# A change to a kernel

A Trainium2 kernel in raw Bass. Each change is traced through the code before it is run; then its result is given, and at the end why.

## The inputs

From the reference program:

~~~python
D_MODEL = 1024
BATCH = 1
SEQ = 1024
DEPTH = 2
CHUNK = 64
N_META = 16
Q_BLOCK = 128
A_HEADS = 4
A_DH = 64
A_DV = 2 * A_DH
A_QK = A_HEADS * 2 * A_DH
A_W = A_HEADS * A_DV
B_HEADS = 8
B_DH = 64
B_W = B_HEADS * B_DH
EVEN_W = A_W + B_W
EVEN_SPLITS = (A_QK, A_QK, A_W, A_W, B_W, B_W, B_W, B_W)
EVEN_IN = 2 * A_QK + 2 * A_W + 4 * B_W
C_HEADS = 8
C_NOPE = 128
C_ROPE = 64
C_DV = 128
C_QK = C_NOPE + C_ROPE
Q_LORA = 512
KV_LORA = 256
C_W = C_HEADS * C_DV
ODD_SPLITS = (Q_LORA, KV_LORA, C_ROPE, C_W)
ODD_IN = Q_LORA + KV_LORA + C_ROPE + C_W
ROPE_THETA = 10000.0
LN_EPS = 1e-5
RMS_EPS = 1e-6
ALPHA = (2.0 * DEPTH) ** 0.25
BETA = (8.0 * DEPTH) ** -0.25
N_EVEN = (DEPTH + 1) // 2
N_ODD = DEPTH // 2
kernel_name = "hybrid_diff_stickbreak_mla_streaming"
_drawn_inputs = setup_inputs
def setup_inputs(seed: int = 0) -> dict:
    key = jax.random.key(seed)
    k = jax.random.split(key, 18)
    n = jax.random.normal
    f32 = jnp.float32
    return {
        "x": n(k[0], (BATCH, SEQ, D_MODEL), f32),
        "meta": n(k[1], (N_META, D_MODEL), f32),
        "ln_g": 1.0 + 0.02 * n(k[2], (DEPTH, D_MODEL), f32),
        "ln_b": 0.02 * n(k[3], (DEPTH, D_MODEL), f32),
        "ev_w_in": n(k[4], (N_EVEN, D_MODEL, EVEN_IN), f32) * D_MODEL ** -0.5,
        "ev_w_out": n(k[5], (N_EVEN, EVEN_W, D_MODEL), f32) * (EVEN_W ** -0.5 * BETA),
        "ev_lam_q1": 0.1 * n(k[6], (N_EVEN, A_DH), f32),
        "ev_lam_k1": 0.1 * n(k[7], (N_EVEN, A_DH), f32),
        "ev_lam_q2": 0.1 * n(k[8], (N_EVEN, A_DH), f32),
        "ev_lam_k2": 0.1 * n(k[9], (N_EVEN, A_DH), f32),
        "ev_subln": 1.0 + 0.02 * n(k[10], (N_EVEN, A_DV), f32),
        "od_w_in": n(k[11], (N_ODD, D_MODEL, ODD_IN), f32) * D_MODEL ** -0.5,
        "od_q_norm": 1.0 + 0.02 * n(k[12], (N_ODD, Q_LORA), f32),
        "od_w_uq": n(k[13], (N_ODD, Q_LORA, C_HEADS * C_QK), f32) * Q_LORA ** -0.5,
        "od_kv_norm": 1.0 + 0.02 * n(k[14], (N_ODD, KV_LORA), f32),
        "od_w_ukv": n(k[15], (N_ODD, KV_LORA, C_HEADS * (C_NOPE + C_DV)), f32) * KV_LORA ** -0.5,
        "od_w_out": n(k[16], (N_ODD, C_W, D_MODEL), f32) * (C_W ** -0.5 * BETA),
    }
def setup_inputs(seed=0):
    import zlib
    import numpy as np
    out = dict(_drawn_inputs(seed))
    spreads = {}
    factors = {'meta': 4.227,
     'ev_lam_q1': 64.0,
     'ev_lam_k1': 6.28,
     'ev_lam_q2': 4.479,
     'ev_lam_k2': 8.0,
     'ev_subln': 8.0,
     'od_q_norm': 8.0,
     'od_w_uq': 2.98,
     'od_kv_norm': 8.0}
    for name, (base, spread) in spreads.items():
        noise = np.random.default_rng([zlib.crc32(name.encode()), seed]).standard_normal(out[name].shape)
        drawn = base * np.exp(spread * noise) if base else spread * noise
        out[name] = jnp.asarray(drawn.astype(out[name].dtype))
    for name, factor in factors.items():
        out[name] = (out[name] * factor).astype(out[name].dtype)
    return out
~~~

## The kernel

This version passes the check below. Parts that the changes do not touch are left out, as marked.

~~~python
import concourse.bass as bass
from concourse import mybir
from collections import namedtuple
from contextlib import ExitStack
import math
import numpy as np
F32 = mybir.dt.float32
F32R = mybir.dt.float32r
BF16 = mybir.dt.bfloat16
F16 = mybir.dt.float16
ALU = mybir.AluOpType
ACT = mybir.ActivationFunctionType
AX_X = mybir.AxisListType.X
META, SEQ, D = 16, 1024, 1024
TOK = META + SEQ
KD = D // 128
# ... lines 17 to 19 left out
NB = SEQ // 128
A_UNITS, B_UNITS, HEADS = 4, 4, 8
UNITS = A_UNITS + B_UNITS
DH = 64
SCALE64 = DH ** -0.5
SLOPES = [2.0 ** (-8.0 * (h + 1) / A_UNITS) for h in range(A_UNITS)]
# ... lines 26 to 31 left out
NRING = 3
SCORE_BANKS = ((2, 3), (2, 3, 4))
TURN_BANKS = ((4, 5, 6), (5, 6), (5, 6))
META_Q = NB
# ... lines 36 to 44 left out
def query_cols(i):
    return (0, META) if i == META_Q else (META + 128 * i, 128)
# ... lines 47 to 56 left out
KT_OF = {"q0": KD, "k0": KD, "v0": KD, "g0": KD, "cq": KD, "ckv": KD, "kpe": KD, "g1": KD,
# ... lines 58 to 62 left out
def make_groups():
# ... lines 64 to 69 left out
    for u in range(HEADS):
        groups += [(1, "C", u, 0, b) for b in pairs]
    for g, group in enumerate(groups):
        tsteps += [(g, i, slot) for slot, i in enumerate(group[4])]
# ... lines 74 to 81 stand in the diff
    return [g for g in range(len(GROUPS)) if GROUPS[g][0] == layer and GROUPS[g][2] == u]
def chunk_of(i):
    q0, _ = query_cols(i)
    return next(c for c, (c0, w) in enumerate(CHUNKS) if q0 + 128 <= c0 + w)
# ... lines 86 to 114 left out
PROJ = BEFORE[0] + WITHIN[0] + BEFORE[1] + WITHIN[1]
TILES = [[s[1:3] for s in BEFORE[n] + WITHIN[n] if s[1] not in NORMS and s[3] == 0] for n in range(2)]
O_STEPS = [("O", 0, b) for b in [META_Q] + list(range(NB))] + [("O", 1, b) for b in range(NB)]
O_AT = {s: n for n, s in enumerate(O_STEPS)}
WEIGHTS = TILES[0] + [("wo0", k) for k in range(KD)] + [("y", n) for n in range(NB + 1)] \
    + TILES[1] + [("wo1", k) for k in range(KD)] + [("y", n) for n in range(NB + 1, 2 * NB + 1)]
# ... lines 121 to 127 stand in the diff
        self.free = dict.fromkeys(RANK, 0)
        self.order = {e: [] for e in RANK}
        self.banks = banks
    def put(self, engine, line, step, ns, after=(), tail=0):
        self.lines.setdefault((engine, line), []).append((step, ns, [k for k in after if k], tail))
# ... lines 133 to 140 left out
    def run(self):
        while True:
            best = None
            for engine in RANK:
                heads = []
                for rank, line in enumerate(RANK[engine]):
                    steps = self.lines.get((engine, line))
                    at = self.begins(engine, line, steps[0][2]) if steps else None
                    if at is not None:
                        heads.append((at, rank, line))
                if heads:
                    first = min(heads)[0] + NEAR[engine]
                    at, rank, line = min((h for h in heads if h[0] <= first), key=lambda h: h[1])
# ... lines 154 to 157 left out
            at, engine, line = best
            step, ns, _, tail = self.lines[engine, line].pop(0)
# ... lines 160 to 170 left out
def weave(layer):
    L = Lines(len(TURN_BANKS[layer]))
# ... lines 173 to 177 left out
    t0 = s_steps[0][1]
    def last_score(u, c):
        c0, w = CHUNKS[c]
# ... lines 181 to 184 left out
    def made(t):
        return P_OWNER[t], ("C", t)
    def emptied(g):
        return ("pe", ("T", g - 2, len(turns_of(GROUPS[g - 2][4])) - 1)) if g - 2 >= groups[0] else None
    def evacuated(s):
        return ("dve", s) if s in within else None
    for n, s in enumerate(s_steps):
        _, t, m, c = s
        g, i, slot = TSTEPS[t]
        _, kind, u, head, _ = GROUPS[g]
        chunks = score_chunks(i)
        w = chunks[c][1]
        after = [freed(s_steps[n - len(banks)])] if n >= len(banks) else []
        if m == 0 and c == 0 and head == 0:
            cq = chunk_of(i)
            copied = ("P", "qr", u - u % 2, cq) if layer else ("P", "q0", u, cq)
            after += [("pool", copied)] if copied in within else []
            after += [evacuated(("P", "qn", u, cq))] if layer else []
# ... lines 203 to 209 stand in the diff
                  + [made(t - 4)] * (kind == "C" and c == 0 and t - 4 >= t0), 90)
        if c == len(chunks) - 1 and kind != "B":
            L.put("dve", "M", ("M", t, m), 210 if c else 90, [("dve", s)], 90)
            n_all = keys_of(i)
# ... lines 214 to 217 left out
        if c == len(chunks) - 1 and m == maps_of(kind) - 1:
            n_all = keys_of(i)
            if kind == "A":
                L.put("dve", "C", ("C", t), 1.4 * n_all + 800, [("act", ("E", t, 1)), emptied(g)], 90)
            elif kind == "C":
# ... lines 223 to 232 stand in the diff
        turns = turns_of(blocks)
        for k, tiles in enumerate(turns):
            n, cols = 0, 0
            wide = META if blocks == [META_Q] else 256
# ... lines 237 to 246 left out
            L.put("pe", "X", x, (2 if kind == "B" else 3) * 0.46 * cols + 20 * n,
                  [("dve", ("T", g, k)), ("dve", ("Y", g - 1)) if k == 0 and g > groups[0] else None], 170)
            ring.append(x)
        y = ("Y", g)
# ... lines 251 to 267 stand in the diff
            L.put("sp", "F", ("L", u + 1), 65, [("dve", y)], 4500)
    n0 = WEIGHT_AT[TILES[layer][-1]] + 1
    first_w = WEIGHT_AT[next(s[1:3] for s in within if s[1] not in NORMS and s[3] == 0)]
    first_split = first_w + 1 - layer
    def weight(n):
        kind, u = WEIGHTS[n]
        i = STATIONARY.index((kind, u)) if (kind, u) in STATIONARY else None
        slot_of = STATIONARY[i - 2] if i is not None else None
        end = ("P", *slot_of, 2) if slot_of and slot_of[0] != "y" else within[-1]
        done = [("pe", end)] if end in within else []
        if kind in ("wo0", "wo1"):
# ... lines 279 to 285 stand in the diff
        L.put("pool", "W", ("W", n), 430 * kt, ([("sp", ("LW", n))] if n >= first_w + 2 else []) + done, 70)
    for n in range(first_split, n0 + KD + 2):
        weight(n)
    turn = {s: n for n, s in enumerate(within)}
    for s in within:
        _, kind, u, c = s
        c0, w = CHUNKS[c]
        before = [evacuated(within[turn[s] - 2])] if turn[s] >= 2 else []
        ready = []
# ... lines 295 to 297 left out
        else:
            if c == 0:
                ready = [("pool", ("W", WEIGHT_AT[kind, u]))] if WEIGHT_AT[kind, u] >= first_split else []
# ... lines 301 to 309 left out
                      (before + ready if j == 0 else []) + (end if j == steps - 1 else []), 170)
        a, d = {"k0": (700, 870), "q0": (700, 870), "g0": (360, 440), "g1": (360, 440), "rms0": (460, 2750),
                "kn": (360, 440), "qn": (360, 440), "qr": (1450, 2700)}.get(kind, (0, 440))
# ... lines 313 to 319 stand in the diff
        L.put("dve", "P", s, d, [("pe" if kind in NO_HI else "act", s)], 90)
        if kind in ("q0", "qr"):
            L.put("pool", "Q", s, 1400, [("dve", s)], 70)
# ... lines 323 to 331 stand in the diff
    order = {e: [] for e in RANK}
    def every(step, *engines):
        for e in engines or order:
# ... lines 335 to 342 left out
    for layer in range(2):
# ... lines 344 to 361 left out
ORDER = make_orders()
PTURN = {s: n for n, s in enumerate(PROJ)}
N_CONSTS = 7
SLOT = {s: n % 2 for n, s in enumerate(STATIONARY)}
TURN_BEFORE, TURN_BANK = {}, {}
# ... lines 367 to 405 left out
T_TURN, RING, _t, _r = {}, {}, 0, 0
for _s in ORDER["pe"]:
    if _s[0] == "VT":
        T_TURN[_s] = _t
        _t += 1
    if _s[0] == "T":
        T_TURN[_s[1], _s[2]] = _t
# ... lines 413 to 419 left out
for _s in sorted(T_TURN, key=T_TURN.get):
    _layer = _s[1] if _s[0] == "VT" else 2 if isinstance(_s[0], tuple) else GROUPS[_s[0]][0]
    _b = TURN_BANKS[_layer][len(T_BANK) % len(TURN_BANKS[_layer])]
    T_BEFORE.append(_had.get(_b))
# ... lines 424 to 434 stand in the diff
def square_used(k):
    n_cq = QL_T * len(CHUNKS)
    kind, nt, c, j = ("ncq", QL_T, *divmod(k, QL_T)) if k < n_cq else ("nckv", KVL_T, *divmod(k - n_cq, KVL_T))
    if j == nt - 1:
        return "proj_done", PTURN[("P", kind, 0, c)] + 1
    before = c * (nt - 1) + (0 if kind == "ncq" else len(CHUNKS) * (QL_T - 1))
# ... lines 441 to 443 left out
def last_turn(kind, u):
    return PTURN[("P", kind, u, len(CHUNKS) - 1)]
def trunk_kernel(nc, ht, x, meta, w0, wo0, w1, wuq_n, wuq_r, wukv, wo1, lng, lnb, lam, subln,
                 qnorm, kvnorm, dist, masks, eyeb, rope, out):
    yd = nc.dram_tensor("y_scratch", (2, UNITS, 128, TOK), F32, kind="Internal").ap()
    gd = nc.dram_tensor("gate_scratch", (HEADS, 128, TOK), F32, kind="Internal").ap()
    hd = nc.dram_tensor("h1_scratch", (SEQ, D), F32, kind="Internal").ap()
    ctx = ExitStack()
    with ctx:
        def sem(name):
            return ctx.enter_context(nc.semaphore(name))
        def sb(name, shape, dt, where=ctx):
            return where.enter_context(nc.sbuf_tensor(name, shape, dt))
# ... lines 457 to 463 left out
        stat = sb("stat", [128, 4, 16], F32)
# ... lines 465 to 469 left out
        st = ExitStack()
        kst = sb("kst", [128, 2, 2, TOK], F32R, st)
        qst = sb("qst", [128, 2, 2, TOK], F32R, st)
        vt = sb("vt", [128, TOK], F32, st)
        gate = sb("gate", [128, TOK], F32, st)
# ... lines 475 to 480 stand in the diff
        st2.close()
        vtok = sb("vtok", [128, 2, 2, 9, 128], F32R, st)
        ring = sb("ring", [128, NRING, 2, 512], F32R, st)
        tb = sb("tb", [128, 2, 2, TOK], F32, st)
        pb = sb("pb", [128, 2, 2, TOK], F32, st)
        st.close()
        st = ExitStack()
# ... lines 488 to 498 left out
        st = ExitStack()
# ... lines 500 to 507 left out
        pb1 = sb("pb1", [128, 2, 2, TOK], F32, st)
# ... lines 509 to 513 left out
        st = ExitStack()
# ... lines 515 to 518 left out
        bank = [ctx.enter_context(nc.psum_tensor(f"bank{n}", [128, 512], F32)) for n in range(8)]
        PO = bank[7]
        lat = {"ncq": (0, QL_T, 1), "nckv": (QL_T, KVL_T, 1 + QL_T)}
        L0T = dict(ring=ring, pb=pb, vtok=vtok, vt=vt, gate=gate, ot=ot)
        L1T = dict(ring=ring1, pb=pb1, vtok=vtok1, vt=vt1, gate=gate1, ot=ot1)
        def bufs(layer):
# ... lines 525 to 531 stand in the diff
            act_step dve_step pool_step""".split()
        S = {n: sem(n) for n in names}
        def out_bank(n, half):
            return bank[2 * ((n + 1) % 2) + half]
        def slot(name, n):
            return S[f"{name}_{n % 2}"]
        def arrived(eng, name, n):
            eng.wait_ge(slot(name, n), 16 * (n // 2 + 1))
# ... lines 540 to 572 left out
        def group_cols(g):
            blocks = GROUPS[g][4]
            return (0, META) if blocks == [META_Q] else (META + 128 * blocks[0], 256)
        @block.sync
        def _(sp):
            def weights(upto):
                while issued[0] <= min(upto, len(WEIGHTS) - 1):
# ... lines 580 to 592 left out
                    else:
                        dst, src = wraw[:, n % 2, 0:KT_OF[kind] * 128], w_src(kind, u)
# ... lines 595 to 609 left out
            for s in ORDER["sp"]:
                if s[0] == "LW":
                    weights(s[1])
                if s[0] == "P":
                    if s == ("P", "cq", 0, 0):
                        sp.wait_ge(S["tr_lo"], T_TURN[("O", 0, NB - 1), 1] + 1)
                        all_arrived(sp, "h_stored", NB)
                        sp.dma_start(ropet[:, :, :], rope).then_inc(S["rope_in"], 16)
                    if s[1] == "g1" and s[3] == len(CHUNKS) - 1:
                        sp.wait_ge(S["proj_evac"], PTURN[s] + 1)
                        sp.dma_start(gd[s[2]], gtmp[:, s[2] % 2, :]).then_inc(slot("g_stored", s[2]), 16)
                if s in STORE_AT:
                    if s[0] == "F":
                        u = s[1]
                        sp.wait_ge(S["unit_done"], u + 1)
                        dst, src = yd[0, u], ot[:, :]
# ... lines 626 to 634 stand in the diff
                        all_arrived(sp, "g_stored", HEADS)
                    else:
                        sp.wait_ge(S["o_evac"], unit_groups(1, s[1] - 1)[-1] + 1)
                    sp.dma_start(gate1[:, :], gd[s[1]]).then_inc(S["g_loaded"], 16)
                if s[0] == "O" and O_AT[s] in (0, NB + 1):
                    layer = s[1]
                    all_arrived(sp, "y_stored", STORE_AT["Y", unit_groups(layer, UNITS - 1)[-1]] + 1)
                    g_, b_ = (lngb1 if layer else lngb)[:, 0, :], (lngb1 if layer else lngb)[:, 1, :]
                    sp.dma_start(g_, lng[layer:layer + 1, :].to_broadcast([128, D])).then_inc(S["lnp_in"], 16)
                    sp.dma_start(b_, lnb[layer:layer + 1, :].to_broadcast([128, D])).then_inc(S["lnp_in"], 16)
# ... lines 645 to 659 left out
        def _(pool):
            step = [0]
            def tick(ins):
                step[0] += 1
                ins.then_inc(S["pool_step"], 1)
                return step[0]
# ... lines 666 to 673 left out
                pool.wait_ge(S["pool_step"], tick(nc.gpsimd.tensor_scalar(hi, raw, 1.0, 1.0, ALU.mult, ALU.mult)))
                return nc.gpsimd.tensor_tensor(lo, raw, lo_hi(hi), ALU.subtract)
            def split_weights(upto):
                while split_[0] <= min(upto, len(WEIGHTS) - 1):
# ... lines 678 to 684 left out
                    else:
                        kt, i = KT_OF.get(kind, KD), STATIONARY.index((kind, u))
                        if i >= 2:
# ... lines 688 to 690 left out
                            else:
                                pool.wait_ge(S["proj_done"], last_turn(*before) + 1)
# ... lines 693 to 695 left out
            def copy_queries(s):
                _, kind, u, c = s
                c0, w = CHUNKS[c]
                cc = slice(c0, c0 + w)
                pool.wait_ge(S["proj_evac"], PTURN[s] + 1)
# ... lines 701 to 706 stand in the diff
                    ins = nc.gpsimd.tensor_scalar(q[b:b + 64, m, :, cc], lo_hi(q[a:a + 64, m, :, cc]), 1.0, 1.0,
                                                  ALU.mult, ALU.mult)
                    if m == 0:
# ... lines 710 to 716 stand in the diff
                if s[0] == "W":
                    split_weights(s[1])
                if s[0] == "P" and s[1] in ("q0", "qr"):
                    copy_queries(s)
                if s[0] == "P" and s[1] in LATENTS:
                    (t0, nt, _), (c0, w) = lat[s[1]], CHUNKS[s[3]]
# ... lines 723 to 741 stand in the diff
                    n = O_AT[s]
                    split_weights(WEIGHT_AT["y", n] + 2)
                    rs = res1 if layer else res
# ... lines 745 to 747 left out
                    nc.gpsimd.tensor_tensor(rs[0:rows, n % 2, :], rs[0:rows, n % 2, :], lg[0:rows, 1, :],
                                            ALU.add).then_inc(S["h_ready"], 1)
        def p_ready(eng, t):
            eng.wait_ge(S["p_ready_" + P_OWNER[t]], P_COUNT[t])
        def p_free(eng, g):
            if g >= 2:
                eng.wait_ge(S["tr_done"], LAST_T[g - 2] + 1)
        def turn_extent(g, k):
            blocks = GROUPS[g][4]
# ... lines 757 to 762 left out
        def v_parts(s, part):
            _, layer, u, k = s
# ... lines 765 to 773 left out
        def _(act):
# ... lines 775 to 780 left out
            def evacuate(s):
                _, kind, u, c = s
# ... lines 783 to 788 left out
                if kind in ("ncq", "nckv"):
                    t0, nt, _ = lat[kind]
                    if c == 0:
                        act.wait_ge(S["proj_evac"], last_turn(*(("cq", QL_T - 1) if kind == "ncq" else ("ckv", KVL_T - 1))) + 1)
                        act.wait_ge(S["proj_evac"], last_turn("kpe", 0) + 1)
                    for j in range(nt):
# ... lines 795 to 798 left out
                        A(lsq[:, k % 2, 0:w], lraw[:, t0 + j, cc], ACT.Square).then_inc(S["lat_sq"], 1)
# ... lines 800 to 805 left out
                        ins = A(qst[0:64, m, 0, cc], src[64 * m:64 * m + 64, 0:w], ACT.Copy, scale=q_scale(u))
                elif kind == "g0":
                    if c == 0 and u >= 1:
# ... lines 809 to 815 stand in the diff
                        arrived(act, "g_stored", u - 2)
                    ins = A(gtmp[:, u % 2, cc], src[:, 0:w], ACT.Sigmoid)
                elif kind == "rms0":
# ... lines 819 to 821 left out
                elif kind in ("kpe", "qr"):
                    if turn >= 1:
                        act.wait_ge(S["proj_evac"], turn)
# ... lines 825 to 832 left out
            def turned_v(s):
                _, layer, u, k = s
                if k == 0 and u >= 2:
                    g = unit_groups(layer, u - 2)[-1]
                    act.wait_ge(S["pv_done"], RING[g, len(turns_of(GROUPS[g][4])) - 1] + 1)
                act.wait_ge(S["tr_done"], T_TURN[s] + 1)
# ... lines 839 to 841 left out
            def sigmoids(t, c):
                g, i, slot = TSTEPS[t]
                if GROUPS[g][1] != "B":
# ... lines 845 to 857 stand in the diff
                if kind == "B":
                    return
                n = keys_of(i)
# ... lines 861 to 866 left out
                act.wait_ge(S["max_ready"], STATS_DONE[t, m])
                if kind == "A":
                    A(tb[0:rows, t % 2, m, 0:n], tb[0:rows, t % 2, m, 0:n], ACT.Exp, bias=st_(6 + m, 7 + m),
                      scale=SLOPES[u], accum_out=st_(8 + m, 9 + m)).then_inc(S["exp_done"], 1)
                    return
                for c, (c0, w) in enumerate(score_chunks(i)):
                    b = S_CHUNK[t, 0, c]
                    A(pb1[:, g % 2, slot, c0:c0 + w], bank[S_BANK[b]][:, 0:w], ACT.Exp, bias=st_(6, 7),
                      scale=SCALE192, accum_out=st_(8 + c, 9 + c)).then_inc(S["s_free_act"], 1)
# ... lines 876 to 883 left out
            def output(g):
                _, kind, _, _, blocks = GROUPS[g]
# ... lines 886 to 903 left out
            def store_block(s):
# ... lines 905 to 909 left out
                dst = out if layer else hd
                act.dma_start(dst[128 * b:128 * b + 128, :], (res1 if layer else res)[:, n % 2, :])\
                    .then_inc(slot("h_stored", NB * layer + b), 16)
            def turned_h(s):
                b = s[2]
                c0, w = query_cols(b)
                for k in range(2):
                    t = T_TURN[s, k]
                    act.wait_ge(S["tr_done"], t + 1)
# ... lines 919 to 924 left out
            last = None
            for s in ORDER["act"]:
# ... lines 927 to 937 left out
                    output(s[1])
                elif s[0] == "SQ":
# ... lines 940 to 945 stand in the diff
                    if last is not None:
                        store_block(last)
                        if s[1] == 0:
                            turned_h(last)
                    last = s
                elif s[0] == "OT":
                    store_block(last)
                    turned_h(last)
                    last = None
            store_block(last)
        @block.vector
        def _(dve):
            V = nc.vector
            step = [0]
            def then(ins):
                step[0] += 1
                ins.then_inc(S["dve_step"], 1)
                dve.wait_ge(S["dve_step"], step[0])
            def constants():
                dve.wait_ge(S["consts"], 16 * N_CONSTS)
                for j in range(2):
                    then(V.tensor_tensor_reduce(out=lamv[:, 2 * j, :], in0=lamv[:, 2 * j, :], in1=lamv[:, 2 * j + 1, :],
                                                scale=1.0, scalar=0.0, op0=ALU.mult, op1=ALU.add,
# ... lines 969 to 987 left out
            def evacuate(s):
# ... lines 989 to 997 left out
                if kind == "k0":
                    for m in range(2):
                        ins = V.tensor_tensor(kst[64:128, u % 2, m, cc], src[64 * m:64 * m + 64, 0:w],
                                              lo_hi(kst[0:64, u % 2, m, cc]), ALU.subtract)
                elif kind == "q0":
                    for m in range(2):
                        ins = V.scalar_tensor_tensor(
# ... lines 1005 to 1007 left out
                    ins = V.tensor_copy((vt1 if kind == "vn" else vt)[:, cc], src[:, 0:w])
                elif kind == "g0":
                    ins = V.tensor_tensor(gate[:, cc], src[:, 0:w], gate[:, cc], ALU.mult)
                elif kind == "g1":
                    ins = V.tensor_tensor(gtmp[:, u % 2, cc], src[:, 0:w], gtmp[:, u % 2, cc], ALU.mult)
# ... lines 1013 to 1043 left out
                elif kind == "qn":
                    ins = V.tensor_tensor(qh[:, 1, cc], src[:, 0:w], lo_hi(qh[:, 0, cc]), ALU.subtract)
                ins.then_inc(S["proj_evac"], 1)
            def turned_v(s):
                dve.wait_ge(S["tr_hi"], T_TURN[s] + 1)
                for dst, hi, src in v_parts(s, 1):
                    ins = V.tensor_tensor(dst, src, lo_hi(hi), ALU.subtract)
# ... lines 1051 to 1075 left out
            def maxima(t, m):
# ... lines 1077 to 1089 left out
                if n > 1:
                    mx = st_(3 * m, 3 * m + n)
                    V.tensor_tensor_reduce(out=mx, in0=mx, in1=mx, scale=-0.5 * factor, scalar=3.0e38, op0=ALU.add,
                                           op1=ALU.min, accum_out=nm).then_inc(S["max_ready"], 1)
                else:
                    V.tensor_scalar(nm, mx, -factor, None, ALU.mult).then_inc(S["max_ready"], 1)
            def weights(t):
                g, i, slot = TSTEPS[t]
                layer, kind, u, head, _ = GROUPS[g]
# ... lines 1099 to 1101 left out
                P = bufs(layer)["pb"][0:rows, g % 2, slot, :]
# ... lines 1103 to 1105 left out
                if kind == "A":
                    dve.wait_ge(S["exp_done"], MAPS_DONE[t, 1])
                    then(V.reciprocal(st_(12, 14), st_(8, 10)))
                    V.tensor_scalar(P[:, 0:n], tb[0:rows, t % 2, 0, 0:n], st_(12, 13), None, ALU.mult)
                    then(V.tensor_scalar(st_(14, 15), st_(13, 14), small[0:rows, 59:60], None, ALU.mult))
                    V.scalar_tensor_tensor(out=P[:, 0:n], in0=tb[0:rows, t % 2, 1, 0:n], scalar=st_(14, 15), in1=P[:, 0:n],
# ... lines 1112 to 1126 stand in the diff
                    if len(chunks) > 1:
                        then(V.reduce_sum(st_(12, 13), st_(8, 8 + len(chunks)), AX_X))
                        V.reciprocal(st_(13, 14), st_(12, 13)).then_inc(S["inverted"], 1)
                    else:
                        V.reciprocal(st_(13, 14), st_(8, 9)).then_inc(S["inverted"], 1)
            def turned_weights(g, k):
# ... lines 1133 to 1136 left out
                V.tensor_tensor(R[0:rows, r % NRING, 1, 0:w], bank[T_BANK[t]][0:rows, 0:w],
                                lo_hi(R[0:rows, r % NRING, 0, 0:w]), ALU.subtract).then_inc(S["tr_lo"], 1)
            def output(g):
                layer, kind, u, head, blocks = GROUPS[g]
                B = bufs(layer)
                c0, w = group_cols(g)
                O = B["ot"]
                if kind == "A":
                    if u >= 1 and g == unit_groups(0, u)[0]:
                        arrived(dve, "y_stored", STORE_AT["F", u - 1])
# ... lines 1147 to 1162 stand in the diff
                    V.tensor_tensor(O[:, c0:c0 + w], PO[:, 0:w], gate1[:, c0:c0 + w], ALU.mult).then_inc(S["o_evac"], 1)
            def gated(s):
                u = s[1]
                dve.wait_ge(S["proj_evac"], last_turn("rms0", u) + 1)
                V.tensor_tensor(ot[:, :], ot[:, :], gate[:, :], ALU.mult).then_inc(S["unit_done"], 1)
            def norm_block(s):
                _, layer, b = s
# ... lines 1170 to 1175 left out
                if n - (NB + 1) * layer >= 2:
# ... lines 1177 to 1179 left out
                    if layer == 0:
                        dve.wait_ge(S["tr_done"], T_TURN[before, 1] + 1)
                for half in range(2):
                    hs = slice(512 * half, 512 * half + 512)
                    ins = V.scalar_tensor_tensor(out=rs[0:rows, n % 2, hs], in0=xr[0:rows, n % 2, hs], scalar=ALPHA,
# ... lines 1185 to 1238 left out
        def _(pe):
            mm = nc.tensor.matmul
            def project(s):
# ... lines 1242 to 1257 left out
                for k in range(kt):
                    if turn < len(CHUNKS) and k % (KD // 2) == 0:
                        pe.wait_ge(S["x_split"], 2 * turn + k // (KD // 2) + 1)
                    for a, b in ((0, 0), (0, 1), (1, 0)):
                        last = k == kt - 1 and a == 1
# ... lines 1263 to 1268 left out
            def norm_sum(s):
                _, kind, u, c = s
                turn = PTURN[s]
                c0, w = CHUNKS[c]
                if TURN_BEFORE[s] is not None:
                    pe.wait_ge(S["proj_evac"], TURN_BEFORE[s] + 1)
                dst = bank[TURN_BANK[s]][:, 0:w]
# ... lines 1276 to 1278 left out
                else:
                    _, nt, _ = lat[kind]
# ... lines 1281 to 1286 left out
                ins.then_inc(S["proj_done"], 1)
            def turn_v(s):
                _, layer, u, k = s
# ... lines 1290 to 1297 stand in the diff
                for j, tile in enumerate(V_TILES[k]):
                    c0, _ = (0, META) if tile == 0 else (META + 128 * (tile - 1), 128)
                    ins = nc.tensor.transpose(bank[T_BANK[t]][:, 128 * j:128 * j + 128], v[:, c0:c0 + 128], eye[:, :])
                ins.then_inc(S["tr_done"], 1)
            def scores(t, m, c):
                g, i, slot = TSTEPS[t]
                layer, kind, u, head, _ = GROUPS[g]
                q0, rows = query_cols(i)
                chunks = score_chunks(i)
                c0, w = chunks[c]
                if m == 0 and c == 0 and head == 0:
                    cq = chunk_of(i)
                    if layer:
                        pe.wait_ge(S["proj_evac"], PTURN["P", "qn", u, cq] + 1)
                    pe.wait_ge(S["q_copied"], Q_COPY["P", "qr" if layer else "q0", u - u % 2 if layer else u, cq])
# ... lines 1313 to 1315 left out
                dst = bank[S_BANK[b]][:, 0:w]
# ... lines 1317 to 1501 left out
~~~

## The check

Each version is built for the chip and then run in the instruction-level simulator with its race detector on. The run must end, and the outputs must be finite and agree with the reference within bounds. A version can fail by a data race, a semaphore race, a deadlock, NaN or inf, wrong values, a read of memory that it has not written, or a refusal by the build. The simulator fills memory that was never written with NaN and refuses most reads of bytes that still belong to an earlier tile. The race detector takes semaphore waits and drains, with what follows from them, as order. Queue order serves between TensorE's matmuls and transposes, except in the row-tile case below; on another engine it does not order a compute instruction's write after an earlier compute instruction's read, whatever the distance. It also counts as data races, when nothing orders them, two engines on one PSUM bank and 32-partition quadrant, reads included; two matmuls from different row tiles of one tiling mode into one bank and quadrant; and two Pool instructions in which different Q7 cores both read or both write the same 16 partitions, the cores being counted from each operand's start partition. A wait on an engine's compute instruction covers its earlier compute instructions. Most reads of SBUF or PSUM bytes last written under another tensor's name are refused, padding included.

## Change 1, to the kernel above

~~~diff
--- before.py
+++ after.py
@@ -74,8 +74,9 @@
     return groups, tsteps
 GROUPS, TSTEPS = make_groups()
 GROUP_STEPS = {g: [t for t in range(len(TSTEPS)) if TSTEPS[t][0] == g] for g in range(len(GROUPS))}
-P_OWNER = ["pool" if GROUPS[g][1] == "C" or GROUPS[g][1] == "B" and slot == 0 and i != META_Q and GROUPS[g][2] < UNITS - 1 else "dve"
+P_OWNER = ["pool" if GROUPS[g][1] == "C" else "dve"
            for g, i, slot in TSTEPS]
+FIRST_B = min(t for t in range(len(TSTEPS)) if GROUPS[TSTEPS[t][0]][1] == "B")
 def kind_of(t):
     return GROUPS[TSTEPS[t][0]][1]
 def unit_groups(layer, u):
@@ -121,7 +122,7 @@
 WEIGHT_AT = {s: n for n, s in enumerate(WEIGHTS)}
 STATIONARY = [s for s in WEIGHTS if s[0] not in ("wo0", "wo1")]
 NEAR = {"pe": 0, "act": 0, "dve": 0, "pool": 0, "sp": 0}
-RANK = {"pe": "SXTVp", "act": "TSEYQP", "dve": "PTSMCYF", "pool": "CQW", "sp": "FL"}
+RANK = {"pe": "SXTVp", "act": "TSEYQP", "dve": "PTSMCYF", "pool": "CDGQW", "sp": "FL"}
 class Lines:
     def __init__(self, banks):
         self.lines, self.ended, self.turns, self.turned = {}, {}, [], {}
@@ -203,7 +204,7 @@
         masked = c == len(chunks) - 1 and not (i == META_Q and kind == "A")
         L.put("pe", "S", s, pe_ns(w) * (5 if layer else 2) + 57 * masked, after, 170)
         if kind == "B":
-            L.put("act", "S", s, 2 * (0.87 * w + 60), [("pe", s)] + [made(t - 2)] * (c == 0 and t - 2 >= t0), 100)
+            L.put("act", "S", s, 0.87 * w + 60, [("pe", s)] + [made(max(t - 4, FIRST_B - 1))] * (c == 0), 100)
         else:
             L.put("dve", "S", s, 1.06 * w + 150 * (kind == "A") + 70,
                   [("pe", s)] + [made(t - 2)] * (kind == "A" and m == 0 and c == 0 and t - 2 >= t0)
@@ -223,10 +224,7 @@
                 L.put("dve", "C", ("C", t), 260, [("act", ("E", t, 0))], 90)
                 L.put("pool", "C", ("C", t), 0.84 * n_all + 184, [("dve", ("C", t))], 70)
             else:
-                own = P_OWNER[t] == "dve"
-                L.put("dve", "C", ("C", t), 2.45 * n_all + 80 + (1.3 * n_all + 130) * own, [("act", s), emptied(g)], 90)
-                if not own:
-                    L.put("pool", "C", ("C", t), 2.3 * n_all + 200, [("dve", ("C", t))], 70)
+                L.put("dve", "C", ("C", t), 2.45 * n_all + 50, [("act", s), emptied(g)], 90)
     ring = []
     for g in groups:
         _, kind, u, head, blocks = GROUPS[g]
@@ -251,17 +249,19 @@
         over = ("dve", ("Y", g - 1)) if g > groups[0] else None
         if kind == "B":
             L.put("act", "Y", y, 300, [("pe", ring[-1]), over], 100)
-            L.put("dve", "Y", y, 870, [("act", y), evacuated(("P", "g0", u, min(chunk_of(i) for i in blocks))),
-                                       evacuated(("P", "g0", u, max(chunk_of(i) for i in blocks))),
-                                       ("sp", ("F", A_UNITS - 1)) if u == A_UNITS else None], 90)
-            L.put("sp", "F", y, 65, [("dve", y)], 2500)
+            L.put("dve", "Y", y, 600, [("act", y), ("sp", ("F", A_UNITS - 1)) if u == A_UNITS else None], 90)
+            if head:
+                L.put("pool", "G", y, 700, [("dve", y), evacuated(("P", "g0", u, min(chunk_of(i) for i in blocks))),
+                                            evacuated(("P", "g0", u, max(chunk_of(i) for i in blocks)))], 70)
+                L.put("sp", "F", y, 65, [("pool", y)], 2500)
         elif kind == "C":
             L.put("dve", "Y", y, 330, [("pe", ring[-1]), ("sp", ("L", u)) if u else None], 90)
             L.put("sp", "F", y, 65, [("dve", y)], 2500)
         else:
             L.put("dve", "Y", y, 330, [("pe", ring[-1]), ("sp", ("F", u - 1)) if u else None], 90)
         if kind == "A" and g == unit_groups(0, u)[-1]:
-            L.put("act", "Q", ("SQ", u), 1070, [("dve", y), evacuated(("P", "rms0", u - 1, 2))], 100)
+            L.put("act", "Q", ("SQ", u), 1070, [("dve", y), evacuated(("P", "rms0", u - 1, 2)),
+                                                ("pe", ("VT", 0, A_UNITS, 2)) if u == A_UNITS - 1 else None], 100)
             L.put("dve", "F", ("F", u), 1200, [("dve", ("P", "rms0", u, 2)), ("dve", ("P", "g0", u, 2))], 90)
             L.put("sp", "F", ("F", u), 65, [("dve", ("F", u))], 4500)
         if kind == "C" and g == unit_groups(1, u)[-1] and u + 1 < HEADS:
@@ -279,7 +279,7 @@
             done = [("pe", within[-1])]
         stored = []
         if kind == "y":
-            stored = [("sp", ("Y", g)) for g in unit_groups(layer, UNITS - 1) if GROUPS[g][4] == [0, 1]]
+            stored = [("sp", ("Y", unit_groups(layer, UNITS - 1)[1 if layer else 3]))]
         if n >= first_w + 2:
             L.put("sp", "L", ("LW", n), 65, ([("pool", ("W", n - 2))] if n - 2 >= first_split else []) + stored, 4500)
         kt = KT_OF.get(kind, KD)
@@ -313,7 +313,7 @@
         if kind not in NO_HI:
             wait = []
             if kind == "g0" and c == 0 and u >= 1:
-                wait = [("dve", ("F", u - 1)) if u - 1 < A_UNITS else ("dve", ("Y", unit_groups(0, u - 1)[-1]))]
+                wait = [("dve", ("F", u - 1)) if u - 1 < A_UNITS else ("pool", ("Y", unit_groups(0, u - 1)[-1]))]
             if kind == "qr" and turn[s]:
                 wait = [evacuated(within[turn[s] - 1])]
             L.put("act", "P", s, a, [("pe", s)] + wait, 100)
@@ -323,9 +323,14 @@
         if kind in ("v0", "vn") and c == 2:
             old = unit_groups(layer, u - 2)[-1] if u >= 2 else None
             gone = ("pe", ("X", old, len(turns_of(GROUPS[old][4])) - 1)) if old is not None else None
+            ready = ("dve", s)
+            if layer == 0 and u >= A_UNITS:
+                free = ("dve", ("P", "rms0", u - 2, 2)) if u < A_UNITS + 2 else None
+                L.put("pool", "D", ("D", u), 2900, [ready, free, ("pe", ("VT", 0, u - 1, 2))], 70)
+                ready = ("pool", ("D", u))
             for k in range(3):
                 v = ("VT", layer, u, k)
-                L.put("pe", "V", v, 330, [("dve", s)], 170)
+                L.put("pe", "V", v, 330, [ready], 170)
                 L.put_turned(v, ("act", "T", v, 430, [("pe", v), gone], 100), ("dve", "T", v, 480, [("act", v)], 90))
     return L
 def make_orders():
@@ -424,11 +429,12 @@
     _had[_b] = len(T_BANK)
     T_BANK.append(_b)
 B_GROUPS = [g for g in range(len(GROUPS)) if GROUPS[g][1] == "B"]
+GATED = {g: n + 1 for n, g in enumerate(g for g in B_GROUPS if GROUPS[g][3] == 1)}
 P_COUNT = [P_OWNER[:t + 1].count(P_OWNER[t]) for t in range(len(TSTEPS))]
 FIRST_C = min(t for t in range(len(TSTEPS)) if GROUPS[TSTEPS[t][0]][1] == "C")
 LAST_T = {g: T_TURN[g, len(turns_of(GROUPS[g][4])) - 1] for g in range(len(GROUPS))}
 V_TILES = [[0, 1, 2], [3, 4, 5], [6, 7, 8]]
-STORES = [s for s in ORDER["dve"] if s[0] == "F" or (s[0] == "Y" and GROUPS[s[1]][1] != "A")]
+STORES = [s for s in ORDER["sp"] if s[0] in ("F", "Y")]
 STORE_AT = {s: n for n, s in enumerate(STORES)}
 def square_at(kind, c, j):
     return QL_T * c + j if kind == "ncq" else QL_T * len(CHUNKS) + KVL_T * c + j
@@ -475,6 +481,7 @@
         ot = sb("ot", [128, TOK], F32, st)
         sq = sb("sq", [128, TOK], F32, st)
         otmp = sb("otmp", [64, 256], F32, st)
+        vlast = sb("vlast", [64, 2, 2, NB + 1], F32, st)
         distt = sb("distt", [128, TOK], F16, st)
         st2 = ExitStack()
         xin = sb("xin", [128, KD, TOK], F32, st2)
@@ -525,7 +532,7 @@
             return L1T if layer else L0T
         names = """consts const_pool x_in_0 x_in_1 x_in_2 x_in_3 x_in_4 x_in_5 x_hi x_split
             w_raw_0 w_raw_1 w_ready proj_done proj_hi proj_evac q_copied lat_sq lsq_used lat_split
-            s_done s_free_dve s_free_act max_ready exp_done scanned inverted p_ready_dve p_ready_pool
+            s_done s_free_dve s_free_act max_ready exp_done inverted v_stepped y_gated p_ready_dve p_ready_pool
             tr_done tr_hi tr_lo pv_done o_tmp o_evac sq_done unit_done y_stored_0 y_stored_1
             g_stored_0 g_stored_1 g_loaded lam_exp rope_in lnp_in res_in_0 res_in_1
             y_done y_evac ln_stats ln_mid ln_rstd ln_norm ln_scaled h_ready h_stored_0 h_stored_1
@@ -626,9 +633,11 @@
                     else:
                         layer, kind, u, head, _ = GROUPS[s[1]]
                         c0, w = group_cols(s[1])
-                        rows = slice(DH * head, DH * head + DH) if kind == "B" else slice(0, 128)
-                        sp.wait_ge(S["o_evac"], s[1] + 1)
-                        dst, src = yd[layer, u, rows, c0:c0 + w], bufs(layer)["ot"][rows, c0:c0 + w]
+                        if kind == "B":
+                            sp.wait_ge(S["y_gated"], GATED[s[1]])
+                        else:
+                            sp.wait_ge(S["o_evac"], s[1] + 1)
+                        dst, src = yd[layer, u, :, c0:c0 + w], bufs(layer)["ot"][:, c0:c0 + w]
                     sp.dma_start(dst, src).then_inc(slot("y_stored", STORE_AT[s]), 16)
                 if s[0] == "L":
                     if s[1] == 0:
@@ -701,6 +710,8 @@
                 pool.wait_ge(S["w_ready"], split_[0])
                 if weighted[0]:
                     pool.wait_ge(S["p_ready_pool"], weighted[0])
+                if gated[0]:
+                    pool.wait_ge(S["y_gated"], gated[0])
                 q = qst if kind == "q0" else qpe
                 for m in range(2):
                     a, b = (0, 64) if kind == "q0" or m == 0 else (64, 0)
@@ -710,7 +721,34 @@
                         pool.wait_ge(S["pool_step"], tick(ins))
                 ins.then_inc(S["q_copied"], 1)
                 pool.wait_ge(S["q_copied"], Q_COPY[s])
+            def step_values(u):
+                pool.wait_ge(S["proj_evac"], last_turn("v0", u) + 1)
+                if u < A_UNITS + 2:
+                    pool.wait_ge(S["proj_evac"], last_turn("rms0", u - 2) + 1)
+                pool.wait_ge(S["tr_done"], T_TURN["VT", 0, u - 1, 2] + 1)
+                if u > A_UNITS + 1:
+                    pool.wait_ge(S["o_evac"], unit_groups(0, u - 2)[-1] + 1)
+                nc.gpsimd.tensor_scalar(sq[:, 0:1], vt[:, 0:1], -1.0, 1.0, ALU.mult, ALU.mult)
+                pool.wait_ge(S["pool_step"], tick(
+                    nc.gpsimd.tensor_tensor(sq[:, 1:TOK], vt[:, 0:TOK - 1], vt[:, 1:TOK], ALU.subtract)))
+                for h in range(2):
+                    ins = nc.gpsimd.tensor_scalar(vlast[:, u % 2, h, :], vt[DH * h:DH * h + DH, META - 1:TOK:128],
+                                                  1.0, 1.0, ALU.mult, ALU.mult)
+                    if h == 0:
+                        pool.wait_ge(S["pool_step"], tick(ins))
+                ins.then_inc(S["v_stepped"], 1)
+                pool.wait_ge(S["v_stepped"], u - A_UNITS + 1)
+            def gate_group(g):
+                _, _, u, _, blocks = GROUPS[g]
+                c0, w = group_cols(g)
+                for i in blocks:
+                    pool.wait_ge(S["proj_evac"], PTURN["P", "g0", u, chunk_of(i)] + 1)
+                pool.wait_ge(S["o_evac"], g + 1)
+                nc.gpsimd.tensor_tensor(ot[:, c0:c0 + w], ot[:, c0:c0 + w], gate[:, c0:c0 + w], ALU.mult)\
+                    .then_inc(S["y_gated"], 1)
+                gated[0] = GATED[g]
             split_ = [0]
+            gated = [0]
             weighted = [0]
             split_weights(0)
             for s in ORDER["pool"]:
@@ -723,19 +761,18 @@
                     tiles, cc = slice(t0, t0 + nt), slice(c0, c0 + w)
                     pool.wait_ge(S["proj_evac"], PTURN[s] + 1)
                     split(big[:, 0, tiles, cc], big[:, 1, tiles, cc], lraw[:, tiles, cc]).then_inc(S["lat_split"], 1)
+                if s[0] == "D":
+                    step_values(s[1])
+                if s[0] == "Y":
+                    gate_group(s[1])
                 if s[0] == "C" and P_OWNER[s[1]] == "pool":
                     t = s[1]
                     g, i, slot_ = TSTEPS[t]
                     n = keys_of(i)
-                    if GROUPS[g][1] == "C":
-                        pool.wait_ge(S["inverted"], t - FIRST_C + 1)
-                        nc.gpsimd.tensor_scalar(pb1[:, g % 2, slot_, 0:n], pb1[:, g % 2, slot_, 0:n],
-                                                stat[:, t % 4, 13:14], 1.0, ALU.mult, ALU.mult)\
-                            .then_inc(S["p_ready_pool"], 1)
-                    else:
-                        pool.wait_ge(S["scanned"], P_COUNT[t])
-                        nc.gpsimd.tensor_tensor(pb[:, g % 2, slot_, 0:n], pb[:, g % 2, slot_, 0:n],
-                                                tb[:, t % 2, 1, 0:n], ALU.mult).then_inc(S["p_ready_pool"], 1)
+                    pool.wait_ge(S["inverted"], t - FIRST_C + 1)
+                    nc.gpsimd.tensor_scalar(pb1[:, g % 2, slot_, 0:n], pb1[:, g % 2, slot_, 0:n],
+                                            stat[:, t % 4, 13:14], 1.0, ALU.mult, ALU.mult)\
+                        .then_inc(S["p_ready_pool"], 1)
                     weighted[0] = P_COUNT[t]
                 if s[0] == "O":
                     layer, b = s[1], s[2]
@@ -809,7 +846,7 @@
                         if u - 1 < A_UNITS:
                             act.wait_ge(S["unit_done"], u)
                         else:
-                            act.wait_ge(S["o_evac"], unit_groups(0, u - 1)[-1] + 1)
+                            act.wait_ge(S["y_gated"], GATED[unit_groups(0, u - 1)[-1]])
                     ins = A(gate[:, cc], src[:, 0:w], ACT.Sigmoid)
                 elif kind == "g1":
                     if c == 0 and u >= 2:
@@ -845,13 +882,12 @@
                     return
                 rows = META if i == META_Q else 128
                 c0, w = score_chunks(i)[c]
-                if c == 0 and t >= 2:
-                    p_ready(act, t - 2)
+                if c == 0:
+                    p_ready(act, max(t - 4, FIRST_B - 1))
                 b = S_CHUNK[t, 0, c]
                 act.wait_ge(S["s_done"], b + 1)
                 src = bank[S_BANK[b]][0:rows, 0:w]
-                A(tb[0:rows, t % 2, 0, c0:c0 + w], src, ACT.Sigmoid, scale=-SCALE64)
-                A(tb[0:rows, t % 2, 1, c0:c0 + w], src, ACT.Sigmoid, scale=SCALE64).then_inc(S["s_free_act"], 1)
+                A(tb[0:rows, t // 2 % 2, t % 2, c0:c0 + w], src, ACT.Sigmoid, scale=-SCALE64).then_inc(S["s_free_act"], 1)
             def exps(t, m):
                 g, i, slot = TSTEPS[t]
                 layer, kind, u, head, _ = GROUPS[g]
@@ -940,6 +976,8 @@
                     act.wait_ge(S["o_evac"], unit_groups(0, s[1])[-1] + 1)
                     if s[1] >= 1:
                         act.wait_ge(S["proj_evac"], last_turn("rms0", s[1] - 1) + 1)
+                    if s[1] == A_UNITS - 1:
+                        act.wait_ge(S["tr_done"], T_TURN["VT", 0, A_UNITS, 2] + 1)
                     A(sq[:, :], ot[:, :], ACT.Square).then_inc(S["sq_done"], 1)
                 elif s[0] == "O":
                     norm_block(s)
@@ -1112,15 +1150,8 @@
                                            op0=ALU.mult, op1=ALU.add).then_inc(S["p_ready_dve"], 1)
                 elif kind == "B":
                     dve.wait_ge(S["s_free_act"], S_FREED[S_CHUNK[t, 0, len(chunks) - 1]])
-                    skip = tb[0:rows, t % 2, 0, :]
-                    V.memset(P[:, n - 1:n], 1.0)
-                    scan = V.tensor_tensor_scan(P[:, 0:n - 1][:, ::-1], skip[:, 1:n][:, ::-1], skip[:, 1:n][:, ::-1], 1.0,
-                                                ALU.mult, ALU.bypass)
-                    if P_OWNER[t] == "pool":
-                        scan.then_inc(S["scanned"], 1)
-                        return
-                    then(scan)
-                    V.tensor_tensor(P[:, 0:n], P[:, 0:n], tb[0:rows, t % 2, 1, 0:n], ALU.mult)\
+                    skip = tb[0:rows, t // 2 % 2, t % 2, 0:n]
+                    V.tensor_tensor_scan(P[:, 0:n][:, ::-1], skip[:, ::-1], skip[:, ::-1], 1.0, ALU.mult, ALU.bypass)\
                         .then_inc(S["p_ready_dve"], 1)
                 else:
                     dve.wait_ge(S["s_free_act"], S_FREED[S_CHUNK[t, 0, len(chunks) - 1]])
@@ -1147,16 +1178,23 @@
                     dve.wait_ge(S["pv_done"], RING[g, len(turns_of(blocks)) - 1] + 1)
                     V.tensor_copy(O[:, c0:c0 + w], PO[:, 0:w]).then_inc(S["o_evac"], 1)
                     return
-                n = STORE_AT["Y", g]
-                arrived(dve, "y_stored", n - 2)
+                if kind == "C":
+                    arrived(dve, "y_stored", STORE_AT["Y", g] - 2)
                 if kind == "B":
-                    if g == unit_groups(0, A_UNITS)[0]:
+                    if u == A_UNITS:
                         arrived(dve, "y_stored", STORE_AT["F", A_UNITS - 1])
+                    elif head == 0:
+                        arrived(dve, "y_stored", STORE_AT["Y", g - len(B_GROUPS) // (UNITS - A_UNITS) + 1])
                     rows = slice(DH * head, DH * head + DH)
                     dve.wait_ge(S["o_tmp"], B_GROUPS.index(g) + 1)
-                    then(V.tensor_tensor(O[rows, c0:c0 + w], PO[0:64, 0:w], otmp[:, 0:w], ALU.add))
-                    V.tensor_tensor(O[rows, c0:c0 + w], O[rows, c0:c0 + w], gate[rows, c0:c0 + w], ALU.mult)\
-                        .then_inc(S["o_evac"], 1)
+                    for i in blocks:
+                        q0, rows_ = query_cols(i)
+                        at = slice(q0 - c0, q0 - c0 + (META if i == META_Q else 128))
+                        last = 0 if i == META_Q else i + 1
+                        ins = V.scalar_tensor_tensor(out=O[rows, c0 + at.start:c0 + at.stop], in0=PO[0:64, at],
+                                                     scalar=vlast[:, u % 2, head, last:last + 1], in1=otmp[:, at],
+                                                     op0=ALU.add, op1=ALU.add)
+                    ins.then_inc(S["o_evac"], 1)
                 else:
                     dve.wait_ge(S["g_loaded"], 16 * (u + 1))
                     dve.wait_ge(S["pv_done"], RING[g, len(turns_of(blocks)) - 1] + 1)
@@ -1290,8 +1328,12 @@
                 if s == ("VT", 0, 0, 0):
                     pe.wait_ge(S["const_pool"], 4)
                     pe.wait_ge(S["consts"], 16 * N_CONSTS)
-                pe.wait_ge(S["proj_evac"], last_turn("vn" if layer else "v0", u) + 1)
-                v = bufs(layer)["vt"]
+                if layer == 0 and u >= A_UNITS:
+                    pe.wait_ge(S["v_stepped"], u - A_UNITS + 1)
+                    v = sq
+                else:
+                    pe.wait_ge(S["proj_evac"], last_turn("vn" if layer else "v0", u) + 1)
+                    v = bufs(layer)["vt"]
                 t = T_TURN[s]
                 if T_BEFORE[t] is not None:
                     pe.wait_ge(S["tr_lo"], T_BEFORE[t] + 1)
~~~

### Trace

1. Hunks in order.
- `P_OWNER`: B tiles all belong to "dve". New `FIRST_B`.
- `RANK`: Pool gains lines D and G.
- weave: one sigmoid per B chunk, tile distance 4, no Pool product, a "G" step for head 1, `SQ` of unit 3 after `VT 4`, a "D" step before `VT` of units 4 to 7.
- `GATED` is new. `STORES` now follows `ORDER["sp"]`.
- `vlast` [64,2,2,9] F32 is new.
- Semaphores: `scanned` goes, `v_stepped` and `y_gated` arrive.
- sp: B stores cover 128 rows and wait on `y_gated`.
- Pool: `copy_queries` gains a wait; `step_values` and `gate_group` are new.
- ACT: `gate` wait, `tb` indexing, `sq` wait.
- DVE: a single scan per tile; the B output is a scalar_tensor_tensor, and the `arrived(... n - 2)` wait is kept for kind C only.
- PE: `turn_v` reads `sq` for units 4 to 7.

2. Is the algebra right? Let R_j be the product of skips from j to n-1. The old weight is R_{j+1} - R_j, so the sum is v_{n-1} + Σ R_j (v_{j-1} - v_j), with -v_0 at j = 0. `sq[:, 0:1]` holds -v_0 and `sq[:, 1:TOK]` holds v_{j-1} - v_j. `vt[..., META-1:TOK:128]` takes 15, 143, ..., 1039, which is nine values, matching NB+1. META has n = 16 and index 0; block i ends at 15 + 128(i+1) and uses index i+1. Masked keys have skip 1, and their terms telescope. The values agree.

3. Is the new DVE output legal? `in0=PO[0:64, at]` is the only PSUM tensor; `otmp` and `vlast` both start at partition 0, hence in one quadrant. One `o_evac` increment per group is kept, on the last instruction.

4. Who writes `vlast` before DVE reads it? `step_values` increments `v_stepped` on its last copy; PE waits for it before `VT`, and the PV products and `o_tmp` follow from that. For reuse, unit 6 waits on `o_evac` of unit 4's last group and unit 7 on unit 5's. Ordered.

5. Do Pool's cores collide? Copy h = 1 reads partitions 64 to 127 with cores counted from 64, while the subtraction read them with cores 4 to 7. A `pool_step` wait precedes it, and the `v_stepped` wait follows it. `copy_queries` adds `y_gated`, covering `gate_group`. Closed.

6. `sq`: D(4) waits for `rms0` 2 and SQ(3) waits for `VT 4`; D(5) waits for `rms0` 3 and `VT 4`; D(6) waits for `VT 5`. Each overwrite is ordered after the former readers. The projection order behind deadlock freedom is in lines left out.

7. `tb`: the slot is (t//2%2, t%2), period 4. ACT waits on `p_ready(max(t - 4, FIRST_B - 1))`, so tile FIRST_B+4 waits for tile FIRST_B, its slot's predecessor. The first four wait for the last tile before B, which frees the A layout. Closed. The scan covers 0:n, so all of P is written.

8. Stores. `STORES` should be F0..F3 at 0 to 3, since B's `Y` at unit 4 depends on `("sp", ("F", A_UNITS - 1))`. Then come B's head-1 groups. The distance `g - len(B_GROUPS) // (UNITS - A_UNITS) + 1` is consistent with heads alternating over META and four pairs, that is 10 groups and 5 stores a unit: unit 4 has stores 4 to 8, unit 5 has 9 to 13, and so on. The group builder itself is left out. Store n increments `y_stored_{n % 2}` by 16.

9. Does anything keep stores n and n-2, which share a semaphore, from being in flight together? Formerly `arrived(dve, "y_stored", n - 2)` ran before each B output, and the store waits on that output's `o_evac`; so store n was issued only after n-2 had landed. For B this is now gone. sp runs only `sp.wait_ge(S["y_gated"], GATED[s[1]])` and then `dma_start`. `gate_group` waits on `proj_evac` and `o_evac`, not on stores.

10. Unit 4 by hand: each B output waits only for `STORE_AT["F", 3]` = 3, that is `y_stored_1 >= 32`. Store 4 (META) raises `y_stored_0` from 32 toward 48; store 6 then raises it toward 64, and store 8 toward 80. No wait separates the three. They are issued as soon as `y_gated` reaches 1, 3 and 5.

11. Who waits on an intermediate value? Unit 5's first head-0 output asks for `arrived(dve, "y_stored", 4)`, which is `y_stored_0 >= 48`. In DVE's own order all of unit 4's `o_evac` increments precede that wait, so stores 6 and 8 may already be in flight. Eight increments of store 4 and eight of store 6 meet 48 as well as sixteen of store 4 do. The Trainium skill's DMA page warns of exactly this: with two DMAs in flight on one semaphore, a later one's early engine completions can fill the earlier one's count. It also says completion is not FIFO per issuing engine, so sp's issue order closes nothing.

12. Could a later wait repair that? A middle trip: unit 6's first head-0 group waits for store 9 (`y_stored_1 >= 80`), with 11 and 13 on the same semaphore possibly issued. The wait for store m can have m+2 and m+4 eligible as far as DVE's own `y_stored` waits go, since these reach only five stores back. Last trip: unit 7's final pair waits for store 18, with 20 and 22 possible. The pattern repeats and is not repaired. The first C output waits for store 22, with its sibling 24 still unissued; that one is sound.

13. Consequence in data: the guarded write is `ot` under store 4's DMA read. If the count is filled by store 6, DVE may overwrite `ot` before store 4 has read it. The missing order therefore lies in the semaphore first, and the unsafe overwrite follows from it.

14. Remaining places. ACT's `gate` overwrite waits for `y_gated` of the last group of unit u-1, after Pool's reads. `vlast` costs 144 bytes per partition, small. The load of y tiles in lines left out cannot be judged.

15. Weighing: the algebra, the `sq`, `tb` and `vlast` lifetimes and operand rules hold. The dropped n-2 wait leaves up to three DMAs sharing one semaphore while DVE waits on the oldest one's count, on every schedule as far as ordering goes. The forecast is a semaphore race on `y_stored_0`, first at unit 5's first B output; a data race on `ot` ranks second, as a consequence of it.

Verdict before the run: it fails with a semaphore race (chance of passing: 12 in 100).

### Result

The version failed with a semaphore race.

~~~text
SemaphoreRace: DVE (I-5490) waits for semaphore $138 y_stored_0 >= 64, which can be met by SP (I-126) (incremented it to 64) and also by SP (I-132) (incremented it to 80): on hardware the wait may pass after either.
~~~

## Trying a fix

Steps 9 to 11 found it. DVE's `y_stored_0 >= 64` is `arrived` for store 6; SP (I-126) is store 6 and SP (I-132), ending at 80, store 8. Step 11 named 48; the slip is the same. `sp` must wait for n - 2 itself, which covers every B store.

~~~diff
--- before.py
+++ after.py
@@ -635,4 +635,5 @@
                         c0, w = group_cols(s[1])
                         if kind == "B":
+                            arrived(sp, "y_stored", STORE_AT[s] - 2)
                             sp.wait_ge(S["y_gated"], GATED[s[1]])
                         else:
~~~

Each B store is now issued after store n - 2 on its semaphore has landed, so every increment that a DVE wait does not count comes after those it counts. The A and C stores keep their order through DVE. The new wait names stores that `sp` has already issued, and DMAs need nothing further, so it should add no deadlock. What remains is a fault hidden behind this one, likely in left-out lines such as the waits before loads of y tiles. Chance of passing: 83 in 100.

The patched version passed the check.

The pass confirms that chaining each B store behind store n - 2 clears the reported race with no deadlock; it was not run on a chip. The patch cures the fault and keeps the change's scan, gating and 128-row stores. It gives up the overlap of stores that share a semaphore, and `sp` holds back its later DMAs meanwhile. The wait could also stand in DVE's `output`, before each head-1 B output; the head-0 groups have no entry in `STORE_AT`. The forecast's doubt about left-out waits was a guess, and the run showed no such fault.

## Why change 1 failed

The deciding rule comes from the Trainium skill's DMA page: with two DMAs in flight on one semaphore, the later one's early completions can fill the count. Before the change, the unconditional `arrived(dve, "y_stored", n - 2)` protected these lines, because store n needs the output that follows that wait. A chip could be harmed too, since DVE could overwrite `ot` while store 6 still reads it (not run).

The trace in hindsight. The forecast was right. Steps 9 to 11 decided it: the dropped n-2 wait, `sp`'s sole `y_gated` wait, and the skill's rule on shared semaphores. One false step: step 15 put the race "first at unit 5's first B output", which waits for 48. The message names 64, the wait for store 6, two pairs later. By the printed lines the 48 wait looks open in the same way, but the message does not name it, and the orders that `make_orders` builds are left out. Step 13's overwrite of `ot` is closed in the patched version, since the count that DVE waits for now proves that the store has landed. Steps 8 and 10 to 12 rested on the left-out group builder for ten groups a unit; the reported 64 and 80 fit that. Step 6 left the projection order open, and the patched version's run shows no deadlock there.

To carry over. When a change drops or widens the wait that paced DMAs sharing a semaphore, count for each remaining wait how many DMAs later than the awaited one can already be issued on that semaphore. Any such DMA that is not ordered after the awaited one has landed means that the count does not prove the landing.
